# A change to a kernel

A Trainium2 kernel in Tile. Each change is traced through the code before it is run; then its result is given, and at the end why.

## The inputs

From the reference program:

~~~python
D_MODEL = 1024
BATCH = 1
SEQ = 1024
DEPTH = 1
DEC_BATCH = 8
DEC_SEQ = 1
PAST_LEN = 4096
PAGE_SIZE = 128
N_HEADS_A = 8
HEAD_DIM_A = 64
D_ATTN = N_HEADS_A * HEAD_DIM_A
DILATED_PATTERNS = ((128, 1), (512, 4), (2048, 16))
MAX_WINDOW = 2048
NUM_BUCKETS = 32
MAX_DISTANCE = 2048
N_HEADS_B = 16
HEAD_DIM_B = 64
D_INNER = N_HEADS_B * HEAD_DIM_B
N_SSM_GROUPS = 2
HEADS_PER_GROUP = N_HEADS_B // N_SSM_GROUPS
D_STATE = 128
CONV_WIDTH = 4
SSD_CHUNK = 128
D_XBC = D_INNER + 2 * N_SSM_GROUPS * D_STATE
D_MIX = D_ATTN + D_INNER
D_IN_PROJ = 3 * D_ATTN + D_INNER + D_XBC + N_HEADS_B
N_MEM = 256
N_HEADS_X = 4
HEAD_DIM_X = D_MODEL // N_HEADS_X
D_FF = ((8 * D_MODEL // 3 + 127) // 128) * 128
EPS = 1e-6
NEG_INF = -1e30
kernel_name = "hymba_dilated_ssd_macaron_step"
~~~

The reference program's inputs, by name, type and shape:

~~~text
x_prompt: float32 [1, 1024, 1024]
x_sample: float32 [8, 1, 1024]
cache_win_k: float32 [1, 8, 2048, 8, 64]
cache_win_v: float32 [1, 8, 2048, 8, 64]
cache_conv: float32 [1, 8, 3, 1536]
state_ssm: float32 [1, 8, 16, 64, 128]
cache_mem_k: float32 [1, 8, 256, 4, 256]
cache_mem_v: float32 [1, 8, 256, 4, 256]
mem_prompt: float32 [1, 256, 1024]
rel_bias: float32 [32, 8]
g_ffn1: float32 [1, 1024]
w1_gate: float32 [1, 1024, 2816]
w1_up: float32 [1, 1024, 2816]
w1_down: float32 [1, 2816, 1024]
g_mix: float32 [1, 1024]
w_in: float32 [1, 1024, 4112]
conv_w: float32 [1, 4, 1536]
conv_b: float32 [1, 1536]
dt_bias: float32 [1, 16]
a_log: float32 [1, 16]
d_skip: float32 [1, 16]
g_ssm: float32 [1, 1024]
w_out: float32 [1, 1536, 1024]
g_mem: float32 [1, 1024]
w_ck: float32 [1, 1024, 1024]
w_cv: float32 [1, 1024, 1024]
g_cross: float32 [1, 1024]
w_cq: float32 [1, 1024, 1024]
w_co: float32 [1, 1024, 1024]
g_ffn2: float32 [1, 1024]
w2_gate: float32 [1, 1024, 2816]
w2_up: float32 [1, 1024, 2816]
w2_down: float32 [1, 2816, 1024]
g_final: float32 [1024]
~~~

## The kernel

This version passes the check below. Parts that the changes do not touch are left out, as marked.

~~~python
import math
from contextlib import ExitStack, nullcontext
import numpy as np
import concourse.bass as bass
import concourse.tile as tile
from concourse import mybir
from concourse._compat import with_exitstack
F32 = mybir.dt.float32
F32R = mybir.dt.float32r
I32 = mybir.dt.int32
AF = mybir.ActivationFunctionType
OP = mybir.AluOpType
# ... lines 13 to 16 left out
T = SEQ + NDEC
DM = 1024
DFF = 2816
KD = DM // 128
EPS = 1e-6
NEG = -1e30
TGS = ((0, 344), (344, 344), (688, 344))
NTT = SEQ // 128
PA = 388
GR = ((0, PA), (PA, PA), (2 * PA, T - 2 * PA))
# ... lines 27 to 29 left out
FACTOR_ENG = "PPPPDDPPPPPPDP"
SQUARE_ENG = "DAAAAAADAAA"
WEIGHT_DVE = "0600075424654875"
ROWS = ("g_ffn1", "g_mix", "g_cross", "g_ffn2", "g_mem", "g_ssm", "conv_b", "conv_w", "g_final")
# ... lines 34 to 38 left out
def _shape_constants():
# ... lines 40 to 50 left out
    row = np.arange(128)
    heads = ((row % 8)[:, None] == (np.arange(512) // 64)[None]) & (row % 32 < 16)[:, None]
    tok = np.where(row % 32 < 16, row % 32 // 8 * 4 + row // 32, -1)
    tokens = np.stack([tok, row // 8], 1)[:, :, None] == np.arange(8)
# ... lines 55 to 58 left out
def tile_step(ctx, tc, a, o):
# ... lines 60 to 67 left out
    st = {}
    def phase(es, side="left", **pools):
        for key, bufs in pools.items():
# ... lines 71 to 75 left out
        tag, bufs = (("x1", 4), ("x1", 4), ("x2", 2), ("x3", 2))[k // 2]
        return xp.tile([128, T], dt, name=name, tag=tag, bufs=bufs)
    def H(tag, name, dt=F32):
        return st["hp"].tile([128, 1040], dt, name=name, tag=tag, bufs=3)
    def tmp(name, tag=None, shape=(128, 344), dt=F32, bufs=None):
        return st["tp"].tile(list(shape), dt, name=name, tag=tag or name, bufs=bufs)
    def ring(tag, bufs, width):
        return lambda n=344: tp.tile([128, width], F32, name=tag, tag=tag, bufs=bufs)[:, :n]
    sq_, acc_, g1_, u1_ = ring("tu", 4, PA), ring("ts", 3, PA), ring("tg", 2, PA), ring("tv", 2, 344)
    ip = sq_(128).bitcast(I32)
    nc.gpsimd.iota(ip, pattern=[[1, 128]], base=0, channel_multiplier=-1)
    ident = cp.tile([128, 128], F32, name="ident")
    nc.vector.tensor_scalar(ident, ip, 0.0, None, op0=OP.is_equal)
    triu = cp.tile([128, 128], F32, name="triu")
    nc.vector.tensor_scalar(triu, ip, 0.0, None, op0=OP.is_ge)
    one_d = cp.tile([128, 1], F32, name="one_d")
    nc.vector.memset(one_d, 1.0 / DM)
    one_g = cp.tile([128, 1], F32, name="one_g")
    nc.vector.memset(one_g, 1.0 / 512)
    pp = pool(name="psum", bufs=1, space=PSUM)
    def PD(name="pd"):
        return pp.tile([128, 512], F32, name=name, tag="d", bufs=3)
    def PT(name="pt"):
        return pp.tile([128, 4, 128], F32, name=name, tag="t", bufs=2)
    def PO(name="po"):
        return pp.tile([128, 512], F32, name=name, tag="o", bufs=1)
    pair = ExitStack()
    def banks(shape, bufs):
        pair.close()
        st["n"] = st.get("n", 0) + 1
        st["pair"] = pair.enter_context(tc.tile_pool(name=f"pair{st['n']}", bufs=bufs, space=PSUM, reuse_waits="tile"))
        st["shape"], st["bufs"] = shape, bufs
    def PS(name="ps"):
        return st["pair"].tile(list(st["shape"]), F32, name=name, tag="s", bufs=st["bufs"])
    ctx.push(pair)
    banks((128, 512), 2)
    flat = lambda p: p.rearrange("p a b -> p (a b)")
    cols = {name: i * 8 for i, name in enumerate(ROWS[:6])}
    cols["g_final"] = 108
    vin = sq_(128)[:116]
    nc.scalar.dma_start(vin, a["rows"])
    gv = cp.tile([128, 116], F32, name="gv")
    pv = PT("pv")
    nc.tensor.transpose(pv[:, 0, :116], vin, ident[:116, :116])
    nc.vector.tensor_copy(gv, pv[:, 0, :116])
    def gain(name, k):
        c = cols[name] + k
        return gv[:, c:c + 1]
    def rstd(out, ms):
        pn, n = out.shape
        v, y, w = (cp.tile([128, 12], F32, name=nm, tag=nm, bufs=4)[:pn, :n] for nm in ("rs_v", "rs_y", "rs_w"))
        nc.vector.tensor_scalar(v, ms, EPS, None, op0=OP.add)
        nc.vector.tensor_scalar(w.bitcast(I32), v.bitcast(I32), 1, None, op0=OP.logical_shift_right)
        nc.vector.tensor_scalar(y.bitcast(I32), w.bitcast(I32), -1.0, float(0x5f3759df), op0=OP.mult, op1=OP.add)
        for i in range(3):
            nc.vector.scalar_tensor_tensor(w, y, -0.5, y, op0=OP.mult, op1=OP.mult)
            nc.vector.tensor_mul(w, w, v)
            nc.vector.scalar_tensor_tensor(out if i == 2 else y, w, 1.5, y, op0=OP.add, op1=OP.mult)
    def rstd_start(acc, one):
        n = acc.shape[1]
        parts = -(-n // 128)
        w = -(-n // parts)
        pf = flat(PT("prow"))
        for j in range(parts):
            q = min(j * w, n - w)
# ... lines 141 to 148 stand in the diff
            return pf[:, :n]
        return finish
    def rstd_row(acc, one):
        return rstd_start(acc, one)()
    def stats(groups, acc, sq):
        return {"groups": groups, "acc": [acc(n) for _, n in groups], "sq": sq,
                "r": rp.tile([128, T], F32, name="r", tag="r")}
    def norm(g, **kw):
        return {"g": g, "xh": [A(f"xh{k}") for k in range(KD)], "xl": [A(f"xl{k}") for k in range(KD)], **kw}
    def nstat(N, x, k, ti, eng=nc.gpsimd):
        t0, n = N["groups"][ti]
        s = slice(t0, t0 + n)
        acc = N["acc"][ti]
        q = N["sq"](n) if k else acc
        nc.scalar.activation(q, x[k][:, s], AF.Square)
        if k:
# ... lines 165 to 171 stand in the diff
        g, h, l = gain(N["g"], k), N["xh"][k][:, s], N["xl"][k][:, s]
        nc.scalar.activation(h, x[k][:, s], AF.Copy, scale=g)
        nc.vector.scalar_tensor_tensor(l, x[k][:, s], g, h.bitcast(F32), op0=OP.mult, op1=OP.subtract)
    def wt(name, dt):
        return wp.tile([128, 1024], dt, name=name, tag="w", bufs=4)
    def wload(src, dve=0, dst=None):
        raw = wp.tile([128, 1040], F32, name="wr", tag="wr", bufs=2)
        w = src.shape[1] * (src.shape[2] if len(src.shape) == 3 else 1)
        d = raw[:, :w]
        if len(src.shape) == 3:
            d = d.rearrange("p (k c) -> p k c", c=src.shape[2])
        nc.sync.dma_start(d, src)
        hi, lo = dst or (wt(nm, F32R) for nm in ("wh", "wl"))
        nc.scalar.copy(hi[:, :w], raw[:, :w])
        cut = dve * w // 8
        for e, q in ((nc.vector, slice(0, cut)), (nc.gpsimd, slice(cut, w))):
            if q.start < q.stop:
                e.tensor_sub(lo[:, q], raw[:, q], hi[:, q].bitcast(F32))
        return hi, lo
    def blk(W, k, n=128):
        return W[0][:, k * n:(k + 1) * n], W[1][:, k * n:(k + 1) * n]
    def dense(ps, prods):
        last, i = len(prods) * 3 - 1, 0
        for (wh, wl), (h, l) in prods:
            for w, v in ((wh, h), (wh, l), (wl, h)):
                nc.tensor.matmul(ps, w, v, start=i == 0, stop=i == last)
                i += 1
    def cols_of(w, c, n=128):
        return w.rearrange("(k p) n -> p k n", p=128)[:, :, c:c + n]
    P0, P1, R = (slice(t0, t0 + n) for t0, n in GR)
    NR = GR[2][1]
    MATS = ("B11", "B21", "B22", "T2", "T3", "T1", "T4")
    def pair_of(q, name, n):
        return tuple(q.tile([128, n], F32R, name=name + i) for i in "hl")
    def put(dst, src, eng):
        nc.scalar.copy(dst[0], src)
        eng.tensor_sub(dst[1], src, dst[0].bitcast(F32))
    def factors(es, side, F, names):
        phase(es, side, fr=1)
        for nm in names:
            n, w = (KD, NR) if nm == "R" else (KD // 2, PA)
            F[nm] = [pair_of(st["fr"], f"{nm}{k}", w) for k in range(n)]
# ... lines 214 to 240 stand in the diff
            normed(b, x, g, r, k, R)
            put(F["R"][k], b, nc.gpsimd if k % 2 else nc.vector)
    SUMS = {"S1": ("A21", "A22", OP.add), "S2": ("S1", "A11", OP.subtract), "S3": ("A11", "A21", OP.subtract),
            "S4": ("A12", "S2", OP.subtract)}
    def two(n):
        t = wt("fw", F32R)
        return t[:, :n], t[:, n:2 * n]
    def split(hl, src, like=lambda t: t):
        hi, lo = like(hl[0]), like(hl[1])
        st["turn"] = not st.get("turn")
        nc.scalar.copy(hi, src)
        (nc.vector if st["turn"] else nc.gpsimd).tensor_sub(lo, src, hi.bitcast(F32))
        return hl
    def raw_(src):
        t = wp.tile([128, 1040], F32, name="fraw", tag="wr", bufs=2)[:, :1024]
        st["load"] = nc.sync.dma_start(t if len(src.shape) == 2 else t.rearrange("p (k c) -> p k c", c=src.shape[2]), src).ins
        return t
    def three(ps, w, j, v, start, stop):
        js = slice(j * 128, (j + 1) * 128)
        for i, (l, m) in enumerate(((w[0], v[0]), (w[0], v[1]), (w[1], v[0]))):
            nc.tensor.matmul(ps, l[:, js], m, start=bool(start and not i), stop=bool(stop and i == 2), skip_group_check=True)
    ORDER = (("A11", 0, "B11", True), ("S2", 1, "T2", False), ("A12", 0, "B21", False), ("S3", 1, "T3", False),
# ... lines 263 to 269 stand in the diff
            if not m:
                return wt("fs", F32)
            if not held:
                held.append(rp.tile([128, T], F32, name="fs", tag="r"))
            return held[0]
        sets = [[PD("fb") for _ in range(3)] + [PO("fb")], [flat(PT("fb")) for _ in range(2)] + [PS("fb"), PS("fb")]]
        cut = lambda p: p[:, :2 * NR].rearrange("p (i t) -> p i t", t=NR)
        sets = [([p[:, :PA] for p in q[:3]], cut(q[3])) for q in sets]
        for bk, _ in sets:
            h = F["B11"][0][0]
            nc.tensor.matmul(bk[1], h[:, :128], h, start=True, stop=True, skip_group_check=True)
        def bank_set():
            st["set"] = not st.get("set")
            return sets[st["set"]]
        def add_up(name, t, at):
            p, q, op = SUMS[name]
            t[name] = dst = at
            nc.vector.tensor_tensor(dst, t[p], t[q], op=op)
            return dst
        def gate_up(m):
            q = m % 2
            g_, u_ = raw_(cols_of(wg, m * 128)), raw_(cols_of(wu, m * 128))
            t = {"A11": g_[:, :512], "A12": g_[:, 512:], "A21": u_[:, :512], "A22": u_[:, 512:]}
            bk, rb = bank_set()
            b1, b2, b3 = bk
            sums = sums_of(m)
            e = {}
            def mat(name):
                if name == "S2":
                    add_up("S1", t, sums[:, :512])
                if name in SUMS and name not in t:
                    add_up(name, t, sums[:, :512] if name == "S3" else sums[:, 512:1024])
                return split(two(512), t[name])
            def rest(name, w):
                i = name in ("A21", "A22")
                first, last = name in ("A11", "A22"), name in ("A12", "A21")
                for j in range(4):
                    three(rb[:, int(i)], w, j, F["R"][j + (4 if name in ("A12", "A22") else 0)], first and j == 0, last and j == 3)
            def rest_end():
                gr, hr = u1_(NR), u1_(NR)
                nc.scalar.activation(gr, rb[:, 0], AF.Silu)
                nc.vector.scalar_tensor_tensor(hr, rb[:, 1], 0.5, gr, op0=OP.mult, op1=OP.mult)
                put(Hd["R"][q], hr, nc.vector)
            def evac(name):
                if name == "A11":
                    nc.scalar.copy(b2, b1)
                elif name == "S2":
                    e["U2"] = acc_(PA)
                    nc.scalar.copy(e["U2"], b2)
                elif name == "A12":
                    e["g0"] = g1_(PA)
                    nc.scalar.activation(e["g0"], b1, AF.Silu)
                elif name == "S3":
                    e["U3"] = acc_(PA)
                    nc.scalar.copy(e["U3"], b2)
                elif name == "S1":
                    e["u1"] = sq_(PA)
                    nc.vector.tensor_add(e["u1"], b3, e["U3"])
                elif name == "S4":
                    g1, u1 = g1_(PA), e["u1"]
                    nc.vector.tensor_add(g1, b3, e["U2"])
                    nc.scalar.activation(g1, g1, AF.Silu)
                    nc.vector.scalar_tensor_tensor(u1, u1, 0.5, g1, op0=OP.mult, op1=OP.mult)
                    if Hd["plain"]:
                        put(Hd["B22" if q else "B12"], u1, nc.vector)
                    elif q:
                        b12, t1 = Hd["b"]
                        nc.vector.tensor_sub(t1, u1, t1)
                        put(Hd["T2"], t1, nc.vector)
                        put(Hd["B22"], u1, nc.gpsimd)
                        nc.vector.tensor_sub(b12, u1, b12)
                        put(Hd["T3"], b12, nc.gpsimd)
                elif name == "A22":
                    u0, u1 = sq_(PA), e["u1"]
                    nc.vector.scalar_tensor_tensor(u0, b2, 0.5, e["g0"], op0=OP.mult, op1=OP.mult)
                    put(Hd["B21" if q else "B11"], u0, nc.vector)
                    if Hd["plain"]:
                        pass
                    elif q:
                        t2 = Hd["b"][1]
                        nc.vector.tensor_sub(u0, u0, t2)
                        put(Hd["T4"], u0, nc.gpsimd)
                    else:
                        nc.vector.tensor_sub(u0, u1, u0)
                        put(Hd["T1"], u0, nc.gpsimd)
                        Hd["b"] = (u1, u0)
            late = m == 0
            early = {}
            for name, b, f, first in ORDER:
                if late and name == "A21":
                    continue
                if name == "S3":
                    early["S1"] = mat("S1")
                w = early.pop(name, None) or mat(name)
                if f:
                    for j in range(4):
                        three(bk[b], w, j, F[f][j], first and j == 0, j == 3)
                if f:
                    evac(name)
# ... lines 369 to 374 stand in the diff
        def down(m0):
            ra, rb_ = (raw_(wd[m * 128:(m + 1) * 128]) for m in (m0, m0 + 1))
            sums = sums_of(1)
            twice = lambda t: t.rearrange("p (i c) -> p i c", i=2)
            for c in range(2):
                cs = slice(c * 256, (c + 1) * 256)
                wa, wb = twice(ra)[:, :, cs], twice(rb_)[:, :, cs]
                t = {"A11": wa[:, 0], "A21": wa[:, 1], "A12": wb[:, 0], "A22": wb[:, 1]}
                W = {}
                def pair(names, src):
                    hi, lo = split(two(512), src, twice if len(src.shape) == 3 else (lambda x: x))
                    for i, name in enumerate(names):
                        W[name] = hi[:, i * 256:(i + 1) * 256], lo[:, i * 256:(i + 1) * 256]
                def need(name):
                    if name in W:
                        return
                    if name in ("A11", "A21"):
                        pair(("A11", "A21"), wa)
                    elif name in ("A12", "A22"):
                        pair(("A12", "A22"), wb)
                    else:
                        i = 0 if name in ("S1", "S2") else 2
                        for j, nm in enumerate((("S1", "S2"), ("S3", "S4"))[i // 2]):
                            add_up(nm, t, sums[:, (i + j) * 256:(i + j + 1) * 256])
                        pair(("S1", "S2") if i == 0 else ("S3", "S4"), sums[:, i * 256:(i + 2) * 256])
                U = []
                for u in range(2):
                    bk, r2 = bank_set()
                    U.append({"b": bk, "x": (x[2 * c + u], x[2 * c + u + 4]), "r": r2, "j": u})
                def evac(name, e):
                    b1, b2, b3 = e["b"]
                    xa, xb = e["x"]
                    add = nc.vector.tensor_add
                    if name == "A11":
                        nc.scalar.copy(b2, b1)
                    elif name == "S2":
                        add(xa[:, P1], xa[:, P1], b2)
                    elif name == "A12":
                        add(xa[:, P0], xa[:, P0], b1)
                    elif name == "S3":
                        add(xb[:, P1], xb[:, P1], b2)
                    elif name == "S1":
                        add(xb[:, P1], xb[:, P1], b3)
                    elif name == "S4":
                        add(xa[:, P1], xa[:, P1], b3)
                    elif name == "A22":
                        add(xb[:, P0], xb[:, P0], b2)
                def evac_r(name, e):
                    xa, xb = e["x"]
                    if name == "A12":
                        nc.vector.tensor_add(xa[:, R], xa[:, R], e["r"][:, 0])
                    elif name == "A22":
                        nc.vector.tensor_add(xb[:, R], xb[:, R], e["r"][:, 1])
                for name, b, f, first in (ORDER[i] for i in (0, 7, 4, 1, 2, 3, 5, 6)):
                    need(name)
                    w = W[name]
                    if f:
                        for e in U:
                            three(e["b"][b], w, e["j"], Hd[f], first, True)
                            evac(name, e)
                    if name[0] == "A":
                        i, k = int(name in ("A21", "A22")), int(name in ("A12", "A22"))
# ... lines 437 to 439 left out
        def down_last(m0):
            W = {}
            for i in range(2):
                t = raw_(wd[(m0 + i) * 128:(m0 + i + 1) * 128])
                for h, raw in enumerate((t[:, :512], t[:, 512:])):
                    W[i, h] = tuple(st["lw"].tile([128, 512], F32R, name=f"lw{j}", tag=f"lw{j}", bufs=4) for j in "hl")
                    put(W[i, h], raw, nc.gpsimd)
            for ti, (t0, n) in enumerate(GR):
                s = slice(t0, t0 + n)
                V = Hd["R"] if ti == 2 else (Hd[("B11", "B12")[ti]], Hd[("B21", "B22")[ti]])
                for b in range(KD):
# ... lines 451 to 453 left out
                    fin(b, ti)
        last = DFF // 128 - 2
        for m in range(0, DFF // 128, 2):
            for nm in MATS if m < last else ("B11", "B12", "B21", "B22"):
                Hd[nm] = tuple(hid(nm + i, F32R) for i in "hl")
            Hd["R"] = [tuple(st["fh"].tile([128, NR], F32R, name="hR" + i, tag="hR", bufs=4) for i in "hl") for _ in range(2)]
            Hd["plain"] = m == last
            for i in range(2):
                with nullcontext():
                    gate_up(m + i)
                if mid:
                    mid(m + i)
# ... lines 466 to 468 left out
            else:
                turn()
# ... lines 471 to 491 left out
    F = factors(pr_, "right", {}, MATS[:3] + ("R",))
    phase(sx, "right", sx=1)
    x = [X(k, f"x{k}") for k in range(KD)]
    r = rp.tile([128, T], F32, name="r", tag="r")
    msq, rc = (cp.tile([128, 11], F32, name=nm) for nm in ("msq", "rc"))
# ... lines 497 to 505 left out
    def w_next(i):
        if i < KD:
            src = cols_of(w_ck, i * 128)
        else:
            h, c = i % 2, (i - KD) // 2 * 256
            src = w_cv[h * 512:(h + 1) * 512].rearrange("(k p) n -> p k n", p=128)[:, :, c:c + 256]
        queue.append(wload(src, int(WEIGHT_DVE[i])))
# ... lines 513 to 516 left out
    def mem_t():
        for c in range(4):
            p = PT("pmt")
# ... lines 520 to 522 left out
            for j in range(2):
                k, src = c * 2 + j, flat(p)[:, j * 256:(j + 1) * 256]
                nc.scalar.activation(mTh(k), src, AF.Copy, scale=gain("g_mem", k))
                nc.vector.scalar_tensor_tensor(mTl(k), src, gain("g_mem", k), mTh(k).bitcast(F32), op0=OP.mult, op1=OP.subtract)
    def square(xt, i):
# ... lines 528 to 530 left out
        else:
            nc.vector.tensor_tensor_reduce(jk[:n], xt, xt, 1.0 / DM, 0.0, OP.mult, OP.add, msq[:n, i:i + 1])
    def rows_in():
        rstd(rc, msq)
        for dst, t0, t1 in ((mrow, 9, 11), (r, 0, 4), (r, 4, 8), (r, 8, 9)):
            p, w = flat(PT("prow")), 0
# ... lines 537 to 540 left out
            at = t0 * 128 if dst is r else 0
            nc.vector.tensor_copy(dst[:, at:at + w], p[:, :w])
    def mem_k(m):
        W = queue.pop(0)
        p = PD("pmk")
        dense(p[:, :256], [(blk(W, k), (mTh(k), mTl(k))) for k in range(KD)])
# ... lines 547 to 549 left out
        p = PT("pmkt")
# ... lines 551 to 553 left out
        nc.scalar.copy(mkt, flat(p)[:, :256])
        nc.sync.dma_start(o[6][0, 0].rearrange("(t p) h d -> p t (h d)", p=128)[:, :, m * 128:(m + 1) * 128],
                          mkt.rearrange("p (t d) -> p t d", d=128))
    def mem_v(i, ps):
        q4, h = i // 2, i % 2
        W = queue.pop(0)
        for t in range(2):
            for k in range(4):
                (wh_, wl_), kk = blk(W, k, 256), h * 4 + k
                mh_, ml_ = mTh(kk)[:, t * 128:(t + 1) * 128], mTl(kk)[:, t * 128:(t + 1) * 128]
                for c, (l_, r_) in enumerate(((mh_, wh_), (mh_, wl_), (ml_, wh_))):
                    nc.tensor.matmul(ps[t][:, :256], l_, r_, start=kk + c == 0, stop=kk == KD - 1 and c == 2)
# ... lines 566 to 575 left out
    def x_in(t0, t1):
        s = slice(t0 * 128, min(t1 * 128, T))
        w = s.stop - s.start
        tiles = [(t, xin[t].shape[0], xin[t]) for t in range(t0, t1)]
        for k in range(KD):
# ... lines 581 to 583 left out
            if k % 2:
                nc.scalar.copy(x[k][:, s], p[:, :w])
            else:
                nc.vector.tensor_copy(x[k][:, s], p[:, :w])
    def prep(k):
        ts = [sq_(PA) for _ in range(4)] if k % 2 else [acc_(PA), acc_(PA), acc_(PA), g1_(PA)]
        b11, b12, b21, b22 = ts
        for b, i, s in ((b11, k, P0), (b12, k, P1), (b21, k + 4, P0), (b22, k + 4, P1)):
            normed(b, x, "g_ffn1", r, i, s)
        eng = lambda i: nc.vector if FACTOR_ENG[i + 7 * (k % 2)] == "D" else nc.gpsimd
        put(F["B11"][k], b11, eng(0))
        put(F["B21"][k], b21, eng(1))
        nc.vector.tensor_sub(b11, b12, b11)
        put(F["B22"][k], b22, eng(2))
        nc.vector.tensor_sub(b12, b22, b12)
        nc.vector.tensor_sub(b22, b22, b11)
        put(F["T1"][k], b11, eng(3))
        put(F["T2"][k], b22, eng(4))
        nc.vector.tensor_sub(b21, b21, b22)
        put(F["T3"][k], b12, eng(5))
        put(F["T4"][k], b21, eng(6))
# ... lines 605 to 615 left out
    def bias_in(i):
# ... lines 617 to 620 left out
        def rest():
            p = flat(PT("prb"))
            nc.tensor.matmul(p[:nr, :n], wm, hot, start=True, stop=True)
            rb = stage()[:nr, :n]
            nc.scalar.copy(rb, p[:nr, :n])
# ... lines 626 to 629 left out
    for e in START:
# ... lines 631 to 633 left out
        elif e == "t":
            mem_t()
        elif e == "l":
# ... lines 637 to 639 left out
        elif e == "w":
            w_next(nw)
            nw += 1
        elif e == "h":
            bs.append(bias_in(nb))
            nb += 1
        elif e == "b":
            bs.pop(0)()
        elif e == "x":
            x_in(*groups.pop(0))
        elif e == "R":
            rows_in()
        elif e == "f":
            sx.close()
            factors(pr_, "right", F, MATS[3:])
        elif e == "k":
            mem_k(nk)
            nk += 1
        elif e == "v":
# ... lines 659 to 662 left out
        elif e in "0123":
            prep(int(e))
        elif e == "r":
            prep_r(F, x, "g_ffn1", r)
# ... lines 667 to 669 left out
    def mid1(m):
        if m == 3:
            with tc.issue_after(st["load"]):
                nc.sync.dma_start(o[10][0, :, 0:2], a["cache_conv"][0, :, 1:3])
        if m >= 4 and m % 2 == 0 and m < 20:
            h = m // 2 - 2
            with tc.issue_after(st["load"]):
# ... lines 677 to 679 left out
    def turn1():
# ... lines 681 to 683 left out
        M.update(norm("g_mix", **stats(GR, sq_, g1_)))
    def fin1(b, ti):
        t0, n = GR[ti]
        nsplit(M, x, b, slice(t0, t0 + n))
        nstat(M, x, b, ti)
        if ti == 2:
            nc.sync.dma_start(x_scr[b * 128:(b + 1) * 128], x[b])
    ffn(x, F, a["w1_gate"][0], a["w1_up"][0], a["w1_down"][0], fin1, turn1, mid1)
# ... lines 692 to 704 left out
    def proj(N, W, evac, name="pj", banks=None):
        for ti, (t0, n) in enumerate(TGS):
            s = slice(t0, t0 + n)
            p = banks[ti] if banks else PD(name)
            dense(p[:, :n], [(blk(W, k), (N["xh"][k][:, s], N["xl"][k][:, s])) for k in range(KD)])
# ... lines 710 to 713 left out
    def qkv(hp):
        tag = "hb" if hp % 2 else "ha"
        q32, k32, v32 = (H(tag, nm)[:, :T] for nm in ("q32", "k32", "v32"))
# ... lines 717 to 721 left out
        pd8 = PT("pd8")
        for i, v in enumerate((q32, k32, v32)):
            nc.tensor.transpose(pd8[:8, i], v[:, SEQ:T], ident)
        for i, n in ((0, 2), (2, 1)):
            c8 = acc_()[:8, :n * 128]
            nc.vector.tensor_copy(c8, flat(pd8)[:8, i * 128:(i + n) * 128])
# ... lines 728 to 731 left out
    def conv_block(m):
# ... lines 733 to 737 left out
        def ev(p, s, n):
# ... lines 739 to 743 left out
            nc.scalar.copy(tail, raw[:, SEQ:SEQ + 11])
            cv = tq.tile([128, SEQ], F32, name="cv", tag="cv", bufs=1)
            nc.scalar.activation(cv, raw[:, 3:3 + SEQ], AF.Identity, scale=hw(3), bias=hv[:, gg, 0, mi:mi + 1])
            for i in range(3):
                nc.vector.scalar_tensor_tensor(cv, raw[:, i:i + SEQ], hw(i), cv, op0=OP.mult, op1=OP.add)
            th = raw[:, 3:3 + SEQ]
            nc.scalar.activation(th, cv, AF.Tanh)
            nc.vector.scalar_tensor_tensor(cv, th, 1.0, cv, op0=OP.add, op1=OP.mult)
            nc.sync.dma_start(xbc_scr[m * 128:(m + 1) * 128], cv)
            def rows():
# ... lines 754 to 756 left out
                nc.scalar.copy(cvo, q[:11, :128])
                nc.sync.dma_start(o[4][0, 0][:, m * 128:(m + 1) * 128], cvo[0:3])
                nc.sync.dma_start(o[10][0, :, 2, m * 128:(m + 1) * 128], cvo[3:11])
            late.append(rows)
        proj(M, W, ev, "pxbc")
    def z_block(m, tag=sq_):
        W = wload(cols_of(w_in, 1536 + m * 128))
        def ev(p, s, n):
# ... lines 765 to 767 left out
            nc.vector.scalar_tensor_tensor(th, th, 1.0, p, op0=OP.add, op1=OP.mult)
# ... lines 769 to 773 left out
    wdt = pq.tile([128, KD, 16], F32, name="wdt")
    nc.sync.dma_start(wdt, cols_of(w_in, 4096, 16))
    wdg = pq.tile([128, KD, 32], F32, name="wdg")
    nc.vector.memset(wdg, 0.0)
    for k in range(KD):
# ... lines 779 to 790 left out
    nc.vector.tensor_reduce(fold, ident.rearrange("p (i h) -> p h i", h=16), mybir.AxisListType.X, OP.add)
    for t0, n in TGS:
        s = slice(t0, t0 + n)
        p = PD("pdt")
        for k in range(KD):
# ... lines 796 to 798 left out
    pdt = flat(PT("pdtt"))
# ... lines 800 to 812 left out
    nc.vector.tensor_scalar(u_, e_, 2.0, None, op0=OP.add)
# ... lines 814 to 817 left out
    for m in range(17, 1, -2):
        nc.vector.scalar_tensor_tensor(w_, w_, 1.0 / m, u_, op0=OP.add, op1=OP.mult)
    nc.vector.scalar_tensor_tensor(w_, w_, 1.0, e_, op0=OP.add, op1=OP.mult)
    nc.vector.tensor_scalar(dtk, dtk, 0.0, None, op0=OP.max)
    nc.vector.scalar_tensor_tensor(dtk, w_, 2.0, dtk, op0=OP.mult, op1=OP.add)
# ... lines 823 to 826 left out
    pc = PT("pcs")
# ... lines 828 to 836 left out
    p = PT("pdd")
# ... lines 838 to 847 left out
    at = ExitStack()
    phase(at, tq=1)
    tq = st["tq"]
    SL = lambda name, bufs, dt=F32: tq.tile([128, 1024], dt, name=name, tag=name, bufs=bufs)
    def attention(hp, q32, k32, v32):
        vv = tq.tile([128, 8, 2, 2, 64], F32R, name="vv", tag="vv", bufs=1)
        for i, (v, out) in enumerate(((k32, o[2]), (v32, o[3]))):
            for hf in range(2):
                p = PT("pkv")
                for j in range(4):
                    nc.tensor.transpose(p[:, j], v[:, (hf * 4 + j) * 128:(hf * 4 + j + 1) * 128], ident)
                for u in range(2):
                    c = hf * 4 + u * 2
                    sg = sq_()[:, :256]
                    nc.scalar.copy(sg, p[:, u * 2:u * 2 + 2])
                    dst = out[0, 0].rearrange("(t p) h d -> p t (h d)", p=128)[:, c:c + 2, hp * 128:(hp + 1) * 128]
                    nc.sync.dma_start(dst, sg.rearrange("p (t d) -> p t d", d=128))
                    if i:
                        s4 = sg.rearrange("p (c e d) -> p c e d", c=2, e=2)
                        nc.scalar.copy(vv[:, c:c + 2, :, 0], s4)
                        nc.vector.tensor_sub(vv[:, c:c + 2, :, 1], s4, vv[:, c:c + 2, :, 0].bitcast(F32))
        for e in range(2):
# ... lines 870 to 873 left out
            nc.scalar.copy(qs[own, P_], q32[own, P_])
            nc.vector.tensor_sub(qs[lo_, P_], q32[own, P_], qs[own, P_].bitcast(F32))
            nc.scalar.copy(k1[own, P_], k32[own, P_])
            nc.vector.tensor_sub(k1[lo_, P_], k32[own, P_], k1[own, P_].bitcast(F32))
            nc.scalar.copy(k2[lo_, P_], k32[own, P_])
# ... lines 879 to 883 left out
            for b in range(NTT):
# ... lines 885 to 893 left out
                nm = tmp("nm", shape=(128, 1), bufs=4)
                nc.vector.tensor_tensor_reduce(pr[:, :w], ps[:, :w], U[:, 896 - b * 128:1024], -1.0, 3e38, OP.add, OP.min, nm)
                sm = tmp("sm", shape=(128, 1), bufs=4)
                nc.scalar.activation(pr[:, :w], pr[:, :w], AF.Exp, scale=-1.0, bias=nm, accum_out=sm)
# ... lines 898 to 903 left out
                for c in range(0, b + 1, 4):
                    n = min(4, b + 1 - c)
                    tt = tq.tile([128, 4, 2, 128], F32R, name="tt", tag="tt", bufs=2)
                    tts.append(tt)
                    p = PT("ptr")
                    for j in range(n):
                        nc.tensor.transpose(p[:, j], pr[:, (c + j) * 128:(c + j + 1) * 128], ident)
                    nc.scalar.copy(tt[:, :n, 0], p[:, :n])
# ... lines 912 to 917 left out
                if b % 2:
                    og = acc_()[:64, :256].rearrange("p (b t) -> p b t", b=2)
                    nc.scalar.copy(og, po[64:, :, 0])
# ... lines 921 to 925 left out
    for hp in range(4):
        attention(hp, *heads[hp])
        for f in FILL[hp]:
            if isinstance(f, str):
                heads[int(f[1])] = qkv(int(f[1]))
            elif f < 100:
# ... lines 932 to 947 left out
    nc.vector.tensor_reduce(sd, qk8[:8, :512].rearrange("b (h d) -> b h d", d=64), mybir.AxisListType.X, OP.add)
# ... lines 949 to 954 left out
    for b in range(NDEC):
# ... lines 956 to 963 left out
        nc.vector.tensor_reduce(sc[:, 0, b * 8:b * 8 + 8], hd(k0), mybir.AxisListType.X, OP.add)
        nc.vector.tensor_reduce(sc[:, 1:3, b * 8:b * 8 + 8], k12.rearrange("p (j h d) -> p j h d", j=2, d=64),
                                mybir.AxisListType.X, OP.add)
# ... lines 967 to 970 left out
    p = flat(PT("psc"))
# ... lines 972 to 974 left out
    nc.vector.scalar_tensor_tensor(S64[:, 384:385], S64[:, 384:385], math.log(3.0), bdec[:, 384:385], op0=OP.add, op1=OP.add)
# ... lines 976 to 983 left out
    p = PT("ppz")
# ... lines 985 to 994 left out
    p = PT("pgs")
# ... lines 996 to 1012 left out
    def pod_end():
# ... lines 1014 to 1017 left out
        p = PT("pod2")
# ... lines 1019 to 1037 left out
    def ssd(g, c):
# ... lines 1039 to 1056 left out
        p = PT("pcb")
# ... lines 1058 to 1062 left out
        nc.scalar.copy(btk, p[:, 1])
# ... lines 1064 to 1066 left out
        p = PT("pxt")
# ... lines 1068 to 1071 left out
        for u in range(2):
            h4 = slice(g * 8 + u * 4, g * 8 + u * 4 + 4)
            xdt = g1_(256)
            nc.vector.tensor_mul(v8(xdt, 64), v8(flat(p)[:, u * 256:(u + 1) * 256], 64), b64(dtk[:, c, h4], 4))
# ... lines 1076 to 1078 left out
            xd.append(xdt)
        py = PO("py")
# ... lines 1081 to 1088 left out
        for j in range(4):
            m = 4 * g + j
            nc.vector.scalar_tensor_tensor(xc[m][:, ck], xc[m][:, ck], dsk[:, m:m + 1], py[:, j * 128:(j + 1) * 128],
                                           op0=OP.mult, op1=OP.add)
# ... lines 1093 to 1096 left out
        else:
            nc.scalar.copy(hn, pst)
        hst[g] = hn
    def state_out(g):
        p = PT("phs")
# ... lines 1102 to 1104 left out
        nc.scalar.copy(sg, p)
        st["late"] = nc.sync.dma_start(o[5][0, 0, g * 8:g * 8 + 8].rearrange("(j e) p n -> (e p) j n", e=2), sg).ins
    def gate(g, ti):
# ... lines 1108 to 1110 left out
        for u in range(2):
# ... lines 1112 to 1118 left out
            zs.append(zt)
# ... lines 1120 to 1122 left out
        late.append(lambda: nc.scalar.copy(rg[g][:, s], rstd_row(acc, one_g)))
# ... lines 1124 to 1134 left out
    def dec_conv(g):
# ... lines 1136 to 1139 left out
        pf = flat(PT("pcc"))
        for m in range(6):
            nc.tensor.transpose(pf[:, m * 24:(m + 1) * 24], cc_[:, m * 128:(m + 1) * 128], ident[:24, :24])
        nc.vector.tensor_copy(cct.rearrange("p m b i -> p (m b i)"), pf[:, :144])
# ... lines 1144 to 1151 left out
        nc.vector.scalar_tensor_tensor(xd, ct, 1.0, xd, op0=OP.add, op1=OP.mult)
        nc.vector.tensor_mul(dtx[g], xd[:, 0:4], ddb[:, 0, g * 4:g * 4 + 4])
        p = PT("pbc")
# ... lines 1155 to 1157 left out
        nc.vector.tensor_copy(bcT, flat(p)[:8, :256])
        nc.sync.dma_start(bc_scr[g], bcT)
    def dec_ssm(g, b0):
        sv = H("hb", "sv")[:, :1024].rearrange("p (b j n) -> p b j n", b=2, n=128)
        hs = slice(g * 8, g * 8 + 8)
        for u in range(2):
# ... lines 1164 to 1173 left out
            nc.vector.tensor_reduce(yd[g][:, :, b], t1, mybir.AxisListType.X, OP.add)
# ... lines 1175 to 1229 left out
    big = lambda nm: sp.tile([128, T], F32R, name=nm, tag="bc4", bufs=4)
    rg[1] = big("rg1").bitcast(F32)
    gates = {0: (0, 0), 1: (0, 1), 2: (0, 2), 5: (1, 0), 7: (1, 1)}
    for c in range(NTT):
# ... lines 1234 to 1241 left out
        if c == 1:
            oh, ol = [], []
            for k in range(4):
# ... lines 1245 to 1247 left out
                nc.scalar.copy(h_, ot)
                nc.vector.tensor_sub(l_, ot, h_.bitcast(F32))
                oh.append(h_)
                ol.append(l_)
# ... lines 1252 to 1261 left out
    x = [None] * KD
# ... lines 1263 to 1265 left out
    for m in range(4, 8):
        yh[m], yl[m] = (H(tag, nm, F32R)[:, :T] if m < 7 else big(nm) for nm, tag in (("yh", "ha"), ("yl", "hb")))
    for ti in range(3):
# ... lines 1269 to 1274 left out
    N = norm("g_cross", **stats(TGS, acc_, sq_))
    for m in range(KD):
        W = wload(w_out[1024:].rearrange("(k p) n -> p k n", p=128)[:, :, m * 128:(m + 1) * 128])
        for ti, (t0, n) in enumerate(TGS):
# ... lines 1279 to 1284 left out
            nstat(N, x, m, ti)
        nc.sync.dma_start(x2_scr[m * 128:(m + 1) * 128], x[m])
    for ti in range(3):
        for m in range(KD):
            nsplit(N, x, m, slice(TGS[ti][0], sum(TGS[ti])))
# ... lines 1290 to 1292 left out
    r = N["r"]
# ... lines 1294 to 1297 left out
    acts = [None] * KD
# ... lines 1299 to 1302 left out
    nc.vector.tensor_reduce(fold, ident.rearrange("p (g j) -> p j g", j=32)[:, :8], mybir.AxisListType.X, OP.add)
    def cross_q(h):
        q32[h] = [H(tag, "q32")[:, :T] for tag in ("ha", "hb")]
        cqd = cq.tile([8, 256], F32, name="cqd", tag="cqd", bufs=2)
        for d in range(2):
# ... lines 1308 to 1311 left out
            proj(N, W, ev, "pcq", [PS("pcq"), st["pair"].tile([128, 512], F32, name="pcq", tag="q", bufs=1), PO("pcq")] if h + 1 == d else None)
# ... lines 1313 to 1318 left out
            late.append(rows)
        if h == 3:
            flush()
    def cross_dec(h):
# ... lines 1323 to 1327 left out
        for b0 in (0, 4):
            qb = cq.tile([128, 4, 256], F32, name="cqb", tag="cqb", bufs=1)
            nc.sync.dma_start(qb, bass.AP(tensor=cq_scr.tensor, offset=cq_scr[h, b0].offset, ap=[[0, 128], [1, 1024]]))
            for mt in range(2):
                kt = cached(a["cache_mem_k"], b0, mt)
                for b in range(4):
                    nc.vector.tensor_tensor_reduce(kt[:, b], kt[:, b], qb[:, b], 1.0, 0.0, OP.mult, OP.add,
# ... lines 1335 to 1340 left out
        pf = flat(p)[:8, :256]
        nc.vector.tensor_reduce(nm8[:, 0:1], pf, mybir.AxisListType.X, OP.max)
        nc.vector.tensor_scalar(nm8[:, 0:1], nm8[:, 0:1], -1.0, None, op0=OP.mult)
        nc.scalar.activation(S8, pf, AF.Exp, bias=nm8[:, 0:1], accum_out=nm8[:, 1:2])
# ... lines 1345 to 1352 left out
        pof = flat(st["pair"].tile([128, 4, 128], F32, name="cpod", tag="q", bufs=1))
# ... lines 1354 to 1368 left out
        else:
            for d in range(2):
                h_, l_ = (t[:, SEQ:T] for t in acts[2 * h + d])
                nc.scalar.copy(h_, p[:, d, :8])
                nc.vector.tensor_sub(l_, p[:, d, :8], h_.bitcast(F32))
    def cross_att(h):
# ... lines 1375 to 1379 left out
        for src in (mkr, mvr):
            hh = cq.tile([128, 2, 256], F32R, name="mh", tag="mh", bufs=4)
            ll = cq.tile([128, 2, 256], F32R, name="ml", tag="mh", bufs=4)
            nc.scalar.copy(hh, src)
            nc.vector.tensor_sub(ll, src, hh.bitcast(F32))
            hl_.append((hh, ll))
        (mkh, mkl), (mvh, mvl) = hl_
        for hf in range(2):
            qh, ql = (cq.tile([128, 2, 512], F32R, name=nm, tag="qs", bufs=2) for nm in ("qh", "ql"))
            cs = slice(hf * 512, (hf + 1) * 512)
            for d in range(2):
                nc.scalar.copy(qh[:, d], q32[h][d][:, cs])
                nc.vector.tensor_sub(ql[:, d], q32[h][d][:, cs], qh[:, d].bitcast(F32))
            pr = X(4, "cpr")[:, :1024].rearrange("p (j m) -> p j m", m=256)
            for tt in range(2):
# ... lines 1395 to 1402 left out
                nm = tmp("cnm", shape=(128, 2), bufs=4)
                nc.vector.tensor_reduce(nm, ps, mybir.AxisListType.X, OP.max)
                nc.vector.tensor_scalar(nm, nm, -1.0, None, op0=OP.mult)
                sm = tmp("csm", shape=(128, 2), bufs=4)
                for u in range(2):
                    nc.scalar.activation(pr[:, tt * 2 + u], ps[:, u], AF.Exp, bias=nm[:, u:u + 1], accum_out=sm[:, u:u + 1])
# ... lines 1409 to 1411 left out
            th = (X(0, "cth", F32R) if h < 2 else H("ha", "cth", F32R))[:, :1024].rearrange("p (m t) -> p m t", t=512)
            tl = (X(1, "ctl", F32R) if h < 2 else H("hb", "ctl", F32R))[:, :1024].rearrange("p (m t) -> p m t", t=512)
            for mt in range(2):
                p = PT("pct")
                for j in range(4):
                    nc.tensor.transpose(p[:, j], pr[:, j, mt * 128:(mt + 1) * 128], ident)
                nc.scalar.copy(th[:, mt], flat(p))
                nc.vector.tensor_sub(tl[:, mt], flat(p), th[:, mt].bitcast(F32))
            for d in range(2):
                po = PO("cpo")
                i = 0
                for mt in range(2):
                    ds = slice(d * 128, (d + 1) * 128)
                    for l_, r_ in ((mvh, th), (mvh, tl), (mvl, th)):
                        nc.tensor.matmul(po, l_[:, mt, ds], r_[:, mt], start=i == 0, stop=i == 5)
                        i += 1
                if h < 2:
                    og = cq.tile([128, 512], F32, name="cog", tag="cog", bufs=2)
                    nc.scalar.copy(og, po)
                    row = h * 256 + d * 128
                    nc.sync.dma_start(co_scr[row:row + 128, cs], og)
                else:
                    h_, l_ = (t[:, cs] for t in acts[2 * h + d])
                    nc.scalar.copy(h_, po)
                    nc.vector.tensor_sub(l_, po, h_.bitcast(F32))
    def cross_in(k):
        ot = wp.tile([128, 1040], F32, name="cot", tag="wr", bufs=2)[:, :T]
        nc.sync.dma_start(ot, co_scr[k * 128:(k + 1) * 128])
        acts[k] = h_, l_ = A("coh"), A("col")
        nc.scalar.copy(h_, ot)
        nc.vector.tensor_sub(l_, ot, h_.bitcast(F32))
    cross_q(0)
    cross_q(1)
    cross_att(0)
    cross_dec(0)
    cross_q(2)
    cross_att(1)
    cross_dec(1)
    cross_q(3)
    for k in range(4):
        cross_in(k)
    acts[4:] = [(A("coh"), A("col")) for _ in range(4)]
    cross_dec(2)
    cross_att(2)
    cross_dec(3)
    cross_att(3)
    banks((128, 512), 2)
    cc.close()
    hx.close()
    ph, pl, pr_ = ExitStack(), ExitStack(), ExitStack()
    phase(ph, fh=1)
    F = factors(pl, "left", {}, MATS[:3])
    x = [None] * KD
    N = stats(GR, acc_, sq_)
    wco = lambda half, m: w_co[half * 512:half * 512 + 512].rearrange("(k p) n -> p k n", p=128)[:, :, m * 128:(m + 1) * 128]
    for m in range(KD):
        x[m] = X(m, f"x{m}")
        nc.sync.dma_start(x[m], x2_scr[m * 128:(m + 1) * 128])
        W = wload(wco(0, m))
        for t0, n in TGS:
            s = slice(t0, t0 + n)
# ... lines 1473 to 1478 stand in the diff
        for m in range(KD):
            if not ti:
                t = A("cw")
                W[m] = wload(wco(1, m), dst=(t[:, :512], t[:, 512:1024]))
# ... lines 1483 to 1496 stand in the diff
        pl.close()
        pr_.close()
        phase(yx, "right", lw=1)
        st["tp"] = st["lw"]
        st["sqs"] = st["lw"].tile([128, T], F32, name="fsq")
    def fin2(b, ti):
        t0, n = GR[ti]
        s = slice(t0, t0 + n)
        acc = st["sqs"][:, s]
        q = st["lw"].tile([128, PA], F32, name="fq", tag="fq", bufs=3)[:, :n] if b else acc
        nc.scalar.activation(q, x[b][:, s], AF.Square)
        if b:
            (nc.vector if ti == 2 else nc.gpsimd).tensor_add(acc, acc, q)
        nc.scalar.activation(x[b][:, s], x[b][:, s], AF.Copy, scale=gain("g_final", b))
        if b == KD - 1:
            if ti:
                emit(ti - 1)
            fr[ti] = final_rstd(ti)
            if ti == 2:
                emit(ti)
    def blocks(ti):
        return [(t, slice(t * 128, min(t * 128 + 128, T))) for t in range(ti * 3, ti * 3 + 3)]
    def final_rstd(ti):
        pf = PO("pfs")
        for j, (t, tk) in enumerate(blocks(ti)):
            nc.tensor.matmul(pf[:tk.stop - tk.start, j:j + 1], st["sqs"][:, tk], one_d, start=True, stop=True)
        f = tmp("fr", shape=(128, 4), bufs=3)
        full = 3 if ti < 2 else 2
        rstd(f[:, :full], pf[:, :full])
        if full < 3:
            rstd(f[:NDEC, 2:3], pf[:NDEC, 2:3])
        return f
    def emit(ti):
        for j, (t, tk) in enumerate(blocks(ti)):
            w = tk.stop - tk.start
            yt = st["lw"].tile([128, DM], F32, name="yt", tag="yt", bufs=4)
            if w < 128:
                ps = [PD("pfl") for _ in range(2)]
            elif j % 2:
                ps = [flat(PT("pfn")) for _ in range(2)]
            else:
                ps = [PS("pf") for _ in range(2)]
            for k in range(KD):
                nc.tensor.transpose(ps[k // 4][:w, k % 4 * 128:k % 4 * 128 + 128], x[k][:, tk], ident)
# ... lines 1541 to 1547 stand in the diff
        'mem_prompt', 'rel_bias', 'g_ffn1', 'w1_gate', 'w1_up', 'w1_down', 'g_mix', 'w_in', 'conv_w', 'conv_b',
        'dt_bias', 'a_log', 'd_skip', 'g_ssm', 'w_out', 'g_mem', 'w_ck', 'w_cv', 'g_cross', 'w_cq', 'w_co', 'g_ffn2',
        'w2_gate', 'w2_up', 'w2_down', 'g_final']
_OUTS = [((1, 1024, 1024), 'float32'), ((8, 1, 1024), 'float32'), ((1, 1, 1024, 8, 64), 'float32'),
         ((1, 1, 1024, 8, 64), 'float32'), ((1, 1, 3, 1536), 'float32'), ((1, 1, 16, 64, 128), 'float32'),
         ((1, 1, 256, 4, 256), 'float32'), ((1, 1, 256, 4, 256), 'float32'), ((1, 8, 1, 8, 64), 'float32'),
         ((1, 8, 1, 8, 64), 'float32'), ((1, 8, 3, 1536), 'float32'), ((1, 8, 16, 64, 128), 'float32')]
def kernel(**inputs):
    import concourse.bacc as _bacc
    from concourse.bass_utils import run_bass_kernel_spmd as _run
    nc = _bacc.Bacc("TRN2", target_bir_lowering=False, num_devices=1)
    arrays, aps = {}, {}
    given = {name: inputs[name] for name in _INS}
    given["rows"] = np.concatenate([np.asarray(given.pop(name)).reshape(-1, 128) for name in ROWS])
    given.update(_shape_constants())
    for name, v in given.items():
        v = np.ascontiguousarray(v)
        arrays[f"in_{name}_dram"] = v
        aps[name] = nc.dram_tensor(f"in_{name}_dram", v.shape, mybir.dt.from_np(v.dtype), kind="ExternalInput").ap()
    outs = []
    for i, (shape, dtype) in enumerate(_OUTS):
        outs.append(nc.dram_tensor(f"out_{i}_dram", shape, mybir.dt.from_np(np.dtype(dtype)), kind="ExternalOutput").ap())
    with tile.TileContext(nc, schedule_with_timeline_sim=True) as tc:
        tile_step(tc, aps, outs)
    r = _run(nc, [arrays], core_ids=[0])
    return tuple(r.results[0][f"out_{i}_dram"] for i in range(len(_OUTS)))
~~~

## The check

Each version is built for the chip and then run in the instruction-level simulator with its race detector on. The run must end, and the outputs must be finite and agree with the reference within bounds. A version can fail by a data race, a semaphore race, a deadlock, NaN or inf, wrong values, a read of memory that it has not written, or a refusal by the build. The simulator fills memory that was never written with NaN and refuses most reads of bytes that still belong to an earlier tile. Tile gives a tile its slot at its first write; tiles of one tag take their slots in the order in which the code first writes them, while other ready work may be reordered; a deadlock over slots is found when the kernel is built. The race detector takes semaphore waits and drains, with what follows from them, as order. Queue order serves between TensorE's matmuls and transposes, except in the row-tile case below; on another engine it does not order a compute instruction's write after an earlier compute instruction's read, whatever the distance. It also counts as data races, when nothing orders them, two engines on one PSUM bank and 32-partition quadrant, reads included; two matmuls from different row tiles of one tiling mode into one bank and quadrant; and two Pool instructions in which different Q7 cores both read or both write the same 16 partitions, the cores being counted from each operand's start partition. A wait on an engine's compute instruction covers its earlier compute instructions. Most reads of SBUF or PSUM bytes last written under another tensor's name are refused, padding included.

## Change 1, to the kernel above

~~~diff
--- before.py
+++ after.py
@@ -141,8 +141,8 @@
             nc.tensor.matmul(pf[:w, 500 + j:501 + j], acc[:, q:q + w], one, start=True, stop=True)
         c = cp.tile([128, 4], F32, name="rs_c", tag="rs_c", bufs=4)
         rstd(c[:w, :parts], pf[:w, 500:500 + parts])
-        def finish():
-            pf = flat(PT("prow"))
+        def finish(pf=None):
+            pf = flat(PT("prow")) if pf is None else pf
             for j in range(parts):
                 q = min(j * w, n - w)
                 nc.tensor.transpose(pf[:, q:q + w], c[:w, j:j + 1].to_broadcast([w, 128]), ident[:w, :w])
@@ -165,7 +165,7 @@
             N["add", ti] = (nc.vector if k == KD - 1 else eng).tensor_add(acc, acc, q).ins
         if k == KD - 1:
             row = rstd_start(acc, one_d)
-            N["row", ti] = lambda: nc.scalar.copy(N["r"][:, s], row())
+            N["row", ti] = lambda *bank: nc.scalar.copy(N["r"][:, s], row(*bank))
             if not N.get("later"):
                 N["row", ti]()
     def nsplit(N, x, k, s):
@@ -214,27 +214,6 @@
         return F
     def normed(out, x, g, r, k, s):
         nc.vector.scalar_tensor_tensor(out, x[k][:, s], gain(g, k), r[:, s], op0=OP.mult, op1=OP.mult)
-    def prep_p0(F, x, g, r):
-        F["b"] = []
-        for k in range(KD):
-            b = hid("pb")
-            normed(b, x, g, r, k, P0)
-            put(F["B11" if k < 4 else "B21"][k % 4], b, nc.gpsimd if k % 2 else nc.vector)
-            F["b"].append(b)
-    def prep_p1(F, x, g, r):
-        for k in range(KD // 2):
-            b11, b21, b12, b22 = F["b"][k], F["b"][k + 4], hid("pb"), hid("pb")
-            normed(b12, x, g, r, k, P1)
-            nc.gpsimd.tensor_sub(b11, b12, b11)
-            normed(b22, x, g, r, k + 4, P1)
-            put(F["B22"][k], b22, nc.gpsimd)
-            nc.vector.tensor_sub(b12, b22, b12)
-            nc.vector.tensor_sub(b22, b22, b11)
-            put(F["T1"][k], b11, nc.gpsimd)
-            put(F["T2"][k], b22, nc.vector)
-            nc.vector.tensor_sub(b21, b21, b22)
-            put(F["T3"][k], b12, nc.vector)
-            put(F["T4"][k], b21, nc.gpsimd)
     def prep_r(F, x, g, r):
         for k in range(KD):
             b = u1_(NR)
@@ -263,7 +242,7 @@
              ("S1", 2, "T1", True), ("S4", 2, "B22", False), ("A22", 1, "T4", False), ("A21", None, None, False))
     def hid(name, dt=F32):
         return st["fh"].tile([128, PA], dt, name=name, tag="hP", bufs=14)
-    def ffn(x, F, wg, wu, wd, fin, turn, mid=None):
+    def ffn(x, F, wg, wu, wd, fin, turn, mid=None, rest_in=None):
         Hd = {}
         held = []
         def sums_of(m):
@@ -369,6 +348,8 @@
                 if name[0] == "A" and not late:
                     rest(name, w)
             if late:
+                if rest_in:
+                    rest_in(sets[not st["set"]][0][2])
                 for name in ("A11", "A12", "A22", "A21"):
                     rest(name, mat(name))
             rest_end()
@@ -1473,6 +1454,23 @@
             p = PD("pco")
             dense(p[:, :n], [(blk(W, k), (acts[k][0][:, s], acts[k][1][:, s])) for k in range(4)])
             nc.vector.tensor_add(x[m][:, s], x[m][:, s], p[:, :n])
+    N["later"] = True
+    F["v"] = {}
+    def prep_p0(k):
+        b = F["v"]["B21" if k >= 4 else "T1", k % 4] = hid("pb")
+        normed(b, x, "g_ffn2", N["r"], k, P0)
+        put(F["B11" if k < 4 else "B21"][k % 4], b, nc.gpsimd if k % 2 else nc.vector)
+    def prep_p1(k):
+        v = F["v"]
+        b11, b21, b12, b22 = v["T1", k], v["B21", k], *((hid("pb"), hid("pb")) if k < 3 else (g1_(PA), g1_(PA)))
+        normed(b12, x, "g_ffn2", N["r"], k, P1)
+        normed(b22, x, "g_ffn2", N["r"], k + 4, P1)
+        nc.vector.tensor_sub(b11, b12, b11)
+        put(F["B22"][k], b22, nc.gpsimd)
+        nc.vector.tensor_sub(b12, b22, b12)
+        nc.vector.tensor_sub(b22, b22, b11)
+        nc.gpsimd.tensor_sub(b21, b21, b22)
+        v["T2", k], v["T3", k], v["T4", k] = b22, b12, b21
     W = {}
     for ti, (t0, n) in enumerate(GR):
         s = slice(t0, t0 + n)
@@ -1483,14 +1481,26 @@
             p = PD("pco")
             dense(p[:, :n], [(blk(W[m], k), (acts[4 + k][0][:, s], acts[4 + k][1][:, s])) for k in range(4)])
             nc.vector.tensor_add(x[m][:, s], x[m][:, s], p[:, :n])
-            nstat(N, x, m, ti, nc.vector if ti else nc.gpsimd)
+            nstat(N, x, m, ti)
+            if ti and not m:
+                N["row", ti - 1]()
+            if ti == 1 and m:
+                prep_p0(m - 1)
+            if ti == 2 and m:
+                if m == 1:
+                    prep_p0(KD - 1)
+                elif m % 2:
+                    prep_p1(m // 2 - 1)
+    prep_p1(3)
     mx0.close()
     r = N["r"]
     factors(pr_, "right", F, ("R",) + MATS[3:])
-    with tc.issue_after(N["add", 1]):
-        prep_p0(F, x, "g_ffn2", r)
-    prep_p1(F, x, "g_ffn2", r)
-    prep_r(F, x, "g_ffn2", r)
+    for nm, eng in (("T2", nc.vector), ("T1", nc.gpsimd), ("T3", nc.vector), ("T4", nc.gpsimd)):
+        for k in range(KD // 2):
+            put(F[nm][k], F["v"][nm, k], eng)
+    def rest2(bank):
+        N["row", 2](bank)
+        prep_r(F, x, "g_ffn2", r)
     yx = ExitStack()
     fr = {}
     def turn2():
@@ -1541,7 +1551,7 @@
             nc.vector.tensor_scalar(yt[:w, :512], ps[0][:w], fr[ti][:w, j:j + 1], None, op0=OP.mult)
             nc.scalar.activation(yt[:w, 512:], ps[1][:w], AF.Copy, scale=fr[ti][:w, j:j + 1])
             nc.sync.dma_start(o[0][0, tk] if t < NTT else o[1][:, 0], yt[:w])
-    ffn(x, F, a["w2_gate"][0], a["w2_up"][0], a["w2_down"][0], fin2, turn2)
+    ffn(x, F, a["w2_gate"][0], a["w2_up"][0], a["w2_down"][0], fin2, turn2, rest_in=rest2)
     yx.close()
     ph.close()
 _INS = ['x_prompt', 'x_sample', 'cache_win_k', 'cache_win_v', 'cache_conv', 'state_ssm', 'cache_mem_k', 'cache_mem_v',
~~~

### Trace

1. The hunks in order.
 - `rstd_start.finish` takes an optional `pf`, used instead of a new `PT("prow")` (PSUM tag "t", 2 slots).
 - `N["row", ti]` becomes `lambda *bank`.
 - The old `prep_p0` and `prep_p1` are removed, along with 16 `hid("pb")` tiles (tag "hP", 14 slots).
 - `ffn` gains `rest_in`. `gate_up(0)` calls it with `sets[not st["set"]][0][2]` before the late `rest` passes.
 - Near the end, `N["later"] = True`, `F["v"]`, and new `prep_p0(k)` and `prep_p1(k)` appear.
 - The second output loop now interleaves `N["row"]`, `prep_p0` and `prep_p1`, and calls `nstat` with its default engine, Pool, for every add but the last (`k == KD - 1`), which stays on Vector.
 - After `mx0.close()` the T factors are put from `F["v"]`. `rest2` does the last row and `prep_r` inside `ffn`, and `issue_after` is gone.

2. Closures. In `nstat`, `s`, `row` and `acc` are locals of each call, so the three stored lambdas keep their own slices. Earlier callers use `N["row", ti]()`, hence `row()` and `pf=None`, which is the old path. The printed ffn1 call passes no `rest_in`, and the printed START loop uses `prep(int(e))`, not the removed helpers. Whether a left-out line calls them cannot be seen.

3. Which k runs when? With ti=1, m=0 calls row 0, and m=1..7 gives `prep_p0(0)`..`prep_p0(6)`. With ti=2, m=0 calls row 1, m=1 gives `prep_p0(7)`, and m=3, 5, 7 give `prep_p1(0)`, (1), (2). `prep_p1(3)` follows the loop. All eight p0 and four p1 calls happen exactly once. `prep_p1(0)` reads `v["T1",0]` (from p0(0)) and `v["B21",0]` (from p0(4)). `prep_p1(3)` reads those of p0(3) and p0(7). Every key exists before it is read.

4. Are x and r final when read? `prep_p0` reads `x[k][:, P0]`, all eight updated during ti=0, and `r[:, P0]`, copied by row 0 earlier in the code. `prep_p1` reads P1, updated during ti=1, and r from row 1 at ti=2, m=0. The adds concurrent with `prep_p1` touch only R = 776:1032. No unwritten column is read.

5. Arithmetic. Old: b11=b12-b11, B22 from b22, b12=b22-b12, b22=b22-b11, T1=b11, T2=b22, b21=b21-b22, T3=b12, T4=b21. New: the same sequence, with `put(F["B22"][k], b22...)` traced before `b22` is overwritten, and `v["T2"], v["T3"], v["T4"] = b22, b12, b21`. `v["T1",k]` still names b11. `put(B21)` was traced before b21 changed, and that write after read crosses engines under Tile's own dependency tracking. Values match.

6. Slots of "hP": does holding everything until the T puts jam it? p0 takes 8, and p1 with k=0, 1, 2 takes 2 each: 8+6 = 14, exactly the limit. k=3 uses `g1_(PA)` twice, tag "tg", 2 slots. Between there and the puts no printed line asks for "hP" or "tg": `nstat` uses `sq_` ("tu"), and its accumulators are three `acc_` ("ts", 3 slots). The puts need only the factor pool, whose space waits on `mx0` readers (the output-projection matmuls). Those feed from `acts` and W, and their `PD` tiles are drained by Vector adds into x. None needs a fifteenth hP slot. The first `Hd` writes and the `e["g0"]` `g1_` come after the puts in code. No cycle.

7. The held `rs_c` tiles. `rstd_start` for ti=2 runs inside the loop, its `c` waiting until `rest2`. "rs_c" has 4 slots and at most two are waiting at once here. The accumulator is read by the four (or two) matmuls at that time, so `acc_` tiles are released before `e["U2"]` needs "ts".

8. The row bank in `ffn`. Both "t" slots belong to `sets[1]` at that point, so a fresh PT would have blocked. `rest2(bank)` avoids it through `pf = bank`. n = T-776 = 256, parts 2, w 128: transposes write 0:128 and 128:256 of a [128, 388] view inside one 2 KiB bank, and the ScalarE copy reads 0:256, all just written. `gate_up(0)` uses one set. The other set's b3 has no writer yet, because the opening matmuls hit only `bk[1]`. The tile takes its slot at this transpose. If it is the PD tile, three PD tiles fit 3 slots. If it is PS, two fit 2. Either parity of `st["set"]` works.

9. Accumulation bits. `gate_up(1)` first touches that b3 at "S1", flagged `first=True`, so `three` issues start=True on j=0. The Trainium skill's PSUM page says a `first_mm` clears the whole bank's bits over the written quadrants and overwrites. Stale row values cannot be added. The copy out and that later matmul share a bank, and that page requires two engines on one bank and quadrant to be ordered. Tile tracks the same tensor and supplies the wait.

10. `F["R"]` and r. Does anything read R before `prep_r`? With `late`, `rest` is skipped in the ORDER loop, and `rest_in` precedes the four late `rest` calls. r lives in rp tag "r", which `sums_of` also takes for `held`. With m=0 it returns `wt("fs")`, so `held` is first written in `gate_up(1)`, after `prep_r`'s last read of r. Even one "r" slot suffices. `prep_r` uses `u1_` ("tv", 2 slots), each released after its put, before `rest_end` asks for two. x in R is not modified until `down`.

11. Engine legality and removed order. The new Pool operations, `tensor_sub(b21, b21, b22)`, `nstat` adds and T1/T4 puts, all sit in SBUF from partition 0, so each Q7 core keeps its own 16 partitions. Dropping `issue_after(N["add", 1])` removes only a scheduling edge; the data edges come from tile accesses.

12. Space. `phase(ph, fh=1)` and the B factors were already open across this loop, and no tag grows. `hP` is merely written earlier. How the pool places `fh` is in a left-out line, but its bracket is unchanged.

13. Weighing. No fault was found. The riskiest new access is the row transpose into the idle set's third bank inside `gate_up(0)`. It closes with `pf = flat(PT("prow")) if pf is None else pf` and the S1 entry's start flag. Next is the exact fit of 14 "hP" slots, closed by `if k < 3 else (g1_(PA), g1_(PA))`. The forecast is a pass, with residual doubt on left-out pool lines.

Verdict before the run: it passes the check (chance of passing: 88 in 100).

### Result

The version passed the check.

## Why change 1 passed

A near version deadlocked:

~~~text
DeadlockException: Deadlock detected!
Tile prow_20126 (needed by I-20127, InstMatmult from kernel.py::148) is waiting for a slot of tag 't' of pool 'psum' (bufs=2); all of that tag's slots are held by fb_19968, fb_19969.
Tile fw_20233 (needed by I-20234, InstTensorCopy from kernel.py::230) is waiting for a slot of tag 'w' of pool 'weights' (bufs=4); all of that tag's slots are held by fw_20162, fw_20177, fw_20192, fw_20207.
Tile fraw_20427 (needed by I-20428, InstDMACopy from kernel.py::235) is waiting for a slot of tag 'wr' of pool 'weights' (bufs=2); all of that tag's slots are held by fraw_20228, fraw_20230.
[cut]
~~~

From that version to this one:

~~~diff
--- before.py
+++ after.py
@@ -142,6 +142,6 @@
         c = cp.tile([128, 4], F32, name="rs_c", tag="rs_c", bufs=4)
         rstd(c[:w, :parts], pf[:w, 500:500 + parts])
-        def finish():
-            pf = flat(PT("prow"))
+        def finish(pf=None):
+            pf = flat(PT("prow")) if pf is None else pf
             for j in range(parts):
                 q = min(j * w, n - w)
@@ -166,5 +166,5 @@
         if k == KD - 1:
             row = rstd_start(acc, one_d)
-            N["row", ti] = lambda: nc.scalar.copy(N["r"][:, s], row())
+            N["row", ti] = lambda *bank: nc.scalar.copy(N["r"][:, s], row(*bank))
             if not N.get("later"):
                 N["row", ti]()
@@ -350,5 +350,5 @@
             if late:
                 if rest_in:
-                    rest_in()
+                    rest_in(sets[not st["set"]][0][2])
                 for name in ("A11", "A12", "A22", "A21"):
                     rest(name, mat(name))
@@ -1499,6 +1499,6 @@
         for k in range(KD // 2):
             put(F[nm][k], F["v"][nm, k], eng)
-    def rest2():
-        N["row", 2]()
+    def rest2(bank):
+        N["row", 2](bank)
         prep_r(F, x, "g_ffn2", r)
     yx = ExitStack()
~~~

The easiest place to break is the last row of the second FFN. Its transposes now run inside `gate_up(0)`, after `sets` has been built from the banks for the blocks of `ffn`. Two of them come from `[flat(PT("fb")) for _ in range(2)]`, which is every slot of tag "t" (bufs=2).

In the near version, `N["row", 2]()` reached `finish()`, and `pf = flat(PT("prow"))` asked for a third. The message shows this: `prow_20126`, needed by InstMatmult I-20127, waits while `fb_19968` and `fb_19969` hold tag "t". Both are used again by later blocks, so neither is released. The waits on "w" and "wr" likely follow from it.

The passing version hands over `sets[not st["set"]][0][2]` and takes `pf = flat(PT("prow")) if pf is None else pf`, so no third slot of tag "t" is needed. That bank is the idle set's third. Before it, only `bk[1]` of that set was written. Its next use is "S1" in `gate_up(1)`, whose ORDER entry ends in True, so the first matmul there starts afresh and overwrites the row. The PSUM page gives that flag rule; the slot rule comes from the message.

On a chip. No chip run of this version is shown, and a pass in the simulator leaves that open.

The trace in hindsight. The forecast was right. Step 8 decided it: a fresh PT would find both "t" slots in `sets[1]`, and the near run shows exactly that. The count of 14 in step 6 recounts as 8 + 3·2, with k=3 on the two "tg" slots, and R is 1032 − 776 = 256 columns, two transposes. Step 8 left the parity open; 22 gate calls plus four per `down` are even, so the second FFN likely starts on `sets[1]` and the row goes to a PD bank. Step 12 rested on left-out pool lines and step 2 on left-out START lines; the pass settles both for the build.

To carry over. When a helper that allocates a PSUM tile is moved inside a region that holds long-lived banks, count the slots of its tag against those held tiles. If it borrows one of them instead, check that the bank has no live data and that its next matmul group begins with a start flag.
